# A change to a kernel

A Trainium2 kernel in Tile for eight cores. Each change is traced through the code before it is run; then its result is given, and at the end why.

## The reference

~~~python
import math
import jax, jax.numpy as jnp
from jax import lax
import numpy as np
D_MODEL = 1024
BATCH = 1
SEQ = 512
DEPTH = 2
N_META = 16
EXPAND = 2
D_INNER = EXPAND * D_MODEL
GLA_HEADS = 4
GLA_DK = D_INNER // 2
GLA_DV = D_INNER
GLA_HK = GLA_DK // GLA_HEADS
GLA_HV = GLA_DV // GLA_HEADS
GLA_RANK = 16
GLA_TAU = 16.0
GLA_CHUNK = 64
GLA_PROJ = 2 * GLA_DK + GLA_DV + D_INNER + GLA_RANK
DIFF_HEAD_DIM = 128
DIFF_HEADS = D_INNER // (2 * DIFF_HEAD_DIM)
DIFF_PROJ = 4 * D_INNER
DIFF_QBLOCK = 128
REL_BUCKETS = 32
REL_MAX_EXACT = 16
REL_MAX_DIST = 128
EPS = 1e-6
N_GLA = (DEPTH + 1) // 2
N_DIFF = DEPTH // 2
kernel_name = "hybrid_gla_diffattn_meta_trunk"
def rmsnorm(x, g):
    xf = x.astype(jnp.float32)
    y = xf * lax.rsqrt(jnp.mean(xf * xf, axis=-1, keepdims=True) + EPS)
    return (y * g.astype(jnp.float32)).astype(x.dtype)
def head_rms(o):
    return o * lax.rsqrt(jnp.mean(o * o, axis=-1, keepdims=True) + EPS)
def gla_chunk(S, inp):
    q, k, v, lg = inp
    c = q.shape[2]
    b = jnp.cumsum(lg, axis=2)
    causal = jnp.tril(jnp.ones((c, c), dtype=bool))
    rel = b[:, :, :, None, :] - b[:, :, None, :, :]
    decay = jnp.exp(jnp.where(causal[:, :, None], rel, -jnp.inf))
    attn = jnp.einsum('bhid,bhjd,bhijd->bhij', q, k, decay)
    o = (jnp.einsum('bhij,bhjv->bhiv', attn, v)
         + jnp.einsum('bhid,bhdv->bhiv', q * jnp.exp(b), S))
    b_last = b[:, :, -1:, :]
    S_new = (jnp.exp(b_last[:, :, 0, :])[..., None] * S
             + jnp.einsum('bhjd,bhjv->bhdv', k * jnp.exp(b_last - b), v))
    return S_new, o
def gla_branch(xn, w_in, w_gate_up, b_gate, gnorm, w_out):
    B, L, _ = xn.shape
    f32 = jnp.float32
    proj = xn @ w_in
    q, k, v, z, g_lr = jnp.split(
        proj, [GLA_DK, 2 * GLA_DK, 2 * GLA_DK + GLA_DV, 2 * GLA_DK + GLA_DV + D_INNER], axis=-1)
    lg = jax.nn.log_sigmoid((g_lr @ w_gate_up + b_gate).astype(f32)) / GLA_TAU
    def heads(t, hd):
        return t.astype(f32).reshape(B, L, GLA_HEADS, hd).transpose(0, 2, 1, 3)
    q = heads(q, GLA_HK) * (GLA_HK ** -0.5)
    k, lg, v = heads(k, GLA_HK), heads(lg, GLA_HK), heads(v, GLA_HV)
    S0 = jnp.zeros((B, GLA_HEADS, GLA_HK, GLA_HV), f32)
    S1, o_meta = gla_chunk(S0, (q[:, :, :N_META], k[:, :, :N_META],
                                v[:, :, :N_META], lg[:, :, :N_META]))
    n_chunks = (L - N_META) // GLA_CHUNK
    def chunks(t):
        t = t[:, :, N_META:]
        return jnp.moveaxis(t.reshape(B, GLA_HEADS, n_chunks, GLA_CHUNK, t.shape[-1]), 2, 0)
    _, o_real = lax.scan(gla_chunk, S1, (chunks(q), chunks(k), chunks(v), chunks(lg)))
    o_real = jnp.moveaxis(o_real, 0, 2).reshape(B, GLA_HEADS, L - N_META, GLA_HV)
    o = jnp.concatenate([o_meta, o_real], axis=2)
    o = head_rms(o.transpose(0, 2, 1, 3)).reshape(B, L, D_INNER) * gnorm.astype(f32)
    y = jax.nn.silu(z.astype(f32)) * o
    return (y.astype(xn.dtype) @ w_out)
def t5_bucket(n):
    nf = jnp.maximum(n, 1).astype(jnp.float32)
    large = REL_MAX_EXACT + (jnp.log(nf / REL_MAX_EXACT)
                             / math.log(REL_MAX_DIST / REL_MAX_EXACT)
                             * (REL_BUCKETS - REL_MAX_EXACT)).astype(jnp.int32)
    large = jnp.minimum(large, REL_BUCKETS - 1)
    return jnp.where(n < REL_MAX_EXACT, n, large)
def diff_branch(xn, w_in, lam_vecs, gnorm, w_out, rel_table, lambda_init):
    B, L, _ = xn.shape
    H, d = DIFF_HEADS, DIFF_HEAD_DIM
    f32 = jnp.float32
    proj = xn @ w_in
    q, k, v, z = jnp.split(proj, 4, axis=-1)
    lv = lam_vecs.astype(f32)
    lam = jnp.exp(jnp.sum(lv[0] * lv[1])) - jnp.exp(jnp.sum(lv[2] * lv[3])) + lambda_init
    n_blocks = -(-L // DIFF_QBLOCK)
    Lp = n_blocks * DIFF_QBLOCK
    pad = ((0, 0), (0, Lp - L), (0, 0))
    q = jnp.pad(q.astype(f32), pad).reshape(B, n_blocks, DIFF_QBLOCK, H, 2, d)
    q_blocks = q.transpose(1, 0, 3, 4, 2, 5)
    kh = jnp.pad(k.astype(f32), pad).reshape(B, Lp, H, 2, d).transpose(0, 2, 3, 1, 4)
    vh = jnp.pad(v.astype(f32), pad).reshape(B, Lp, H, 2 * d).transpose(0, 2, 1, 3)
    table = rel_table.astype(f32)
    kpos = jnp.arange(Lp, dtype=jnp.int32)
    scale = d ** -0.5
    def block(args):
        qb, start = args
        qpos = start + jnp.arange(DIFF_QBLOCK, dtype=jnp.int32)
        dist = qpos[:, None] - kpos[None, :]
        bias = jnp.moveaxis(table[t5_bucket(jnp.maximum(dist, 0))], -1, 0)
        s = jnp.einsum('bhpqd,bhpkd->bhpqk', qb, kh) * scale + bias[None, :, None]
        s = jnp.where(dist >= 0, s, -jnp.inf)
        p = jax.nn.softmax(s, axis=-1)
        a = p[:, :, 0] - lam * p[:, :, 1]
        return jnp.einsum('bhqk,bhkv->bhqv', a, vh)
    starts = jnp.arange(n_blocks, dtype=jnp.int32) * DIFF_QBLOCK
    o = lax.map(block, (q_blocks, starts))
    o = o.transpose(1, 0, 3, 2, 4).reshape(B, Lp, H, 2 * d)[:, :L]
    o = head_rms(o) * gnorm.astype(f32) * (1.0 - lambda_init)
    y = jax.nn.silu(z.astype(f32)) * o.reshape(B, L, D_INNER)
    return (y.astype(xn.dtype) @ w_out)
def setup_float32(seed: int = 0) -> dict:
    key = jax.random.key(0)
    ks = jax.random.split(key, 16)
    nrm = jax.random.normal
    f32 = jnp.float32
    return {
        "x": nrm(ks[0], (BATCH, SEQ, D_MODEL), f32),
        "meta": nrm(ks[1], (N_META, D_MODEL), f32),
        "g_norm": 1.0 + 0.02 * nrm(ks[2], (DEPTH, D_MODEL), f32),
        "gla_w_in": nrm(ks[3], (N_GLA, D_MODEL, GLA_PROJ), f32) * D_MODEL ** -0.5,
        "gla_w_gate_up": nrm(ks[4], (N_GLA, GLA_RANK, GLA_DK), f32) * GLA_RANK ** -0.5,
        "gla_b_gate": 0.1 * nrm(ks[5], (N_GLA, GLA_DK), f32),
        "gla_gnorm": 1.0 + 0.02 * nrm(ks[6], (N_GLA, D_INNER), f32),
        "gla_w_out": nrm(ks[7], (N_GLA, D_INNER, D_MODEL), f32) * D_INNER ** -0.5,
        "diff_w_in": nrm(ks[8], (N_DIFF, D_MODEL, DIFF_PROJ), f32) * D_MODEL ** -0.5,
        "diff_lam": 0.1 * nrm(ks[9], (N_DIFF, 4, DIFF_HEAD_DIM), f32),
        "diff_gnorm": 1.0 + 0.02 * nrm(ks[10], (N_DIFF, 2 * DIFF_HEAD_DIM), f32),
        "diff_w_out": nrm(ks[11], (N_DIFF, D_INNER, D_MODEL), f32) * D_INNER ** -0.5,
        "rel_bias": 0.5 * nrm(ks[12], (REL_BUCKETS, DIFF_HEADS), f32),
        "g_final": 1.0 + 0.02 * nrm(ks[13], (D_MODEL,), f32),
    }
def reference_float32(x, meta, g_norm, gla_w_in, gla_w_gate_up, gla_b_gate, gla_gnorm, gla_w_out,
              diff_w_in, diff_lam, diff_gnorm, diff_w_out, rel_bias, g_final):
    B = x.shape[0]
    h = jnp.concatenate([jnp.broadcast_to(meta.astype(x.dtype)[None], (B, N_META, D_MODEL)), x], axis=1)
    gi = 0
    di = 0
    for i in range(DEPTH):
        hn = rmsnorm(h, g_norm[i])
        if i % 2 == 0:
            y = gla_branch(hn, gla_w_in[gi], gla_w_gate_up[gi], gla_b_gate[gi],
                           gla_gnorm[gi], gla_w_out[gi])
            gi += 1
        else:
            lambda_init = 0.8 - 0.6 * math.exp(-0.3 * i)
            y = diff_branch(hn, diff_w_in[di], diff_lam[di], diff_gnorm[di], diff_w_out[di],
                            rel_bias, lambda_init)
            di += 1
        h = h + y.astype(h.dtype)
    return rmsnorm(h[:, N_META:], g_final)
_drawn_inputs = setup_float32
def setup_float32(seed=0):
    import zlib
    import numpy as np
    out = dict(_drawn_inputs(seed))
    spreads = {}
    factors = {'gla_gnorm': 4.768, 'diff_gnorm': 8.0, 'g_final': 2.746}
    for name, (base, spread) in spreads.items():
        noise = np.random.default_rng([zlib.crc32(name.encode()), seed]).standard_normal(out[name].shape)
        drawn = base * np.exp(spread * noise) if base else spread * noise
        out[name] = __import__('jax').numpy.asarray(drawn.astype(out[name].dtype))
    for name, factor in factors.items():
        out[name] = (out[name] * factor).astype(out[name].dtype)
    return out
def setup_inputs():
    return {k: jnp.asarray(v).astype(jnp.bfloat16) for k, v in setup_float32(0).items()}
def reference(**inputs):
    out = reference_float32(**{k: v.astype(jnp.float32) for k, v in inputs.items()})
    return jax.tree.map(lambda v: v.astype(jnp.bfloat16), out)
~~~

## The kernel

This version passes the check below. Parts that the changes do not touch are left out, as marked.

~~~python
import math
import numpy as np
import ml_dtypes
from concourse import mybir
import concourse.bass as bass
from concourse.replica_groups import get_cc_xor_peer_info
AF = mybir.ActivationFunctionType
OP = mybir.AluOpType
AX = mybir.AxisListType
BF = mybir.dt.bfloat16
F32 = mybir.dt.float32
U16 = mybir.dt.uint16
L = 528
TN = [16, 128, 128, 128, 128]
# ... lines 15 to 21 left out
ARRIVE = dict(xr1=3.1, xr0=3.1, small=3.9, xr2=5.2, vecs=3.1, vecb=5.3, wv=7.2, xr3=8.0, wq=9.4, xr4=10.2, wz=11.8,
              wk=13.3, wup=13.4, big=14.5, wo=16.1, f32c=16.3, eme=16.3, wk1=17.9, wv1=19.5, relb=19.5, oh=19.6, wq1=21.2,
# ... lines 24 to 58 left out
def _consts():
    p = np.arange(128)[:, None]
    c = np.arange(128)[None, :]
    ident = (p == c).astype(np.float32)
# ... lines 63 to 66 left out
    small = np.concatenate([ident, ones, sel, sel4], axis=1)
# ... lines 68 to 91 left out
class Graph:
    HOP = {"P": 0.17, "A": 0.19, "V": 0.17, "D": 0.0}
    def __init__(self):
        self.nodes, self.writers, self.cls, self.caps, self.ext = [], {}, {}, {}, {}
        self.order = {}
        self.bias = 0.0
    def pool(self, cls, tiles):
        self.caps[cls] = [(0.0, t) for t in tiles]
    ORDERED = ("E", "uq", "uk", "ps", "ms", "p", "dd", "aT")
    def buf(self, key, cls):
        if key not in self.cls:
# ... lines 103 to 117 left out
    def wants(self, n):
        ks = [k for k in n["w"] if k in self.cls]
        if n["eng"] == "P":
            for s in n["succ"]:
                ks += [k for k in self.nodes[s]["w"] if k in self.cls and k not in ks and self.cls[k] != "bank"]
        return ks
    def run(self, B):
        N = self.nodes
# ... lines 126 to 132 left out
        free_t = {"P": 0.0, "A": 0.0, "V": 0.0, "D": 0.0}
        done, left, plan, seen = {}, set(range(len(N))), [], {}
        while left:
            cand = []
            for i in left:
# ... lines 138 to 141 left out
                for d in n["deps"]:
                    same = N[d]["eng"] == n["eng"]
                    t = max(t, done[d] + (0.06 if same and n["eng"] != "P" else 0.0 if same else self.HOP[N[d]["eng"]]))
                for k in n["r"]:
                    t = max(t, self.ext.get(k, 0.0))
                    if self.cls.get(k) == "bank" and k in seen and seen[k][0] != n["eng"]:
# ... lines 148 to 151 left out
                for k in self.wants(n):
                    if k not in B:
                        c = self.cls[k]
                        j = need.get(c, 0)
                        fl = self.caps[c]
# ... lines 157 to 163 left out
            assert cand, "no buffer left: " + str({c: len(v) for c, v in self.caps.items() if not v}) + str([k for k in B if k in self.cls and self.cls[k] == "bank" and uses[k]])
            t0 = min(c[0] for c in cand)
            e = N[min(cand)[2]]["eng"]
            t, _, i = min((c for c in cand if N[c[2]]["eng"] == e and c[0] <= t0 + 0.05), key=lambda c: c[1])
            n = N[i]
            for k in self.wants(n):
                if k not in B:
                    fl = self.caps[self.cls[k]]
# ... lines 172 to 174 left out
            end = t + n["cost"] * (1.5 if n["eng"] == "P" and t < 11.0 else 1.0)
# ... lines 176 to 179 left out
            for k in n["r"]:
                if self.cls.get(k) == "bank":
# ... lines 182 to 185 left out
            for k in set(n["r"]) | set(n["w"]):
                if k in uses:
                    uses[k].discard(i)
                    if not uses[k]:
                        self.caps[self.cls[k]].append((max(done[j] for j in done if k in N[j]["r"] or k in N[j]["w"]) + 0.17, B[k]))
# ... lines 191 to 193 left out
def _act(n):
    return 0.06 + n / 1200.0
def _dve(n, rate=1):
    return 0.07 + n / (960.0 * rate)
def kernel(tc, ins, outs):
    nc = tc.nc
    V, S, P, T, SY = nc.vector, nc.scalar, nc.gpsimd, nc.tensor, nc.sync
# ... lines 201 to 205 left out
    d_eme = nc.inline_tensor(c_eme, name="cs_eme")
    d_oh = nc.inline_tensor(c_oh, name="cs_oh")
    d_toep = nc.dram_tensor("toep", [128 * 383], BF)
    G8 = [list(range(8))]
    g = Graph()
    B = {}
    ALL = list(range(NT))
    REAL = [1, 2, 3, 4]
    pool_cm = tc.sbuf_pool(name="sb", bufs=1)
    ps_cm = tc.psum_pool(name="ps", bufs=1)
    with pool_cm as sb, ps_cm as psp:
        def pool(cls, n, shape, dt):
            g.pool(cls, [sb.tile(shape, dt, name=f"{cls}_{i}") for i in range(n)])
        g.pool("bank", [psp.tile([128, 512], F32, name=f"bank{i}") for i in range(8)])
        pool("xn", 2, [128, 1024], BF)
        pool("junk", 2, [128, 1024], BF)
        pool("sg", 3, [128, 288], F32)
        pool("ab", 3, [128, 128], F32)
        pool("E", 2, [128, 9 * 128], BF)
        pool("uq", 3, [128, 8 * 128], BF)
# ... lines 226 to 232 stand in the diff
        pool("sr", 2, [128, 16], BF)
        pool("hs", 2, [128, 8, 32], BF)
        pool("hg", 2, [128, 8, 32], F32)
        pool("hn", 4, [128, 256], BF)
        pool("p", 4, [128, L], BF)
        pool("dd", 2, [128, 256], BF)
        pool("aT", 2, [128, 640], BF)
        pool("ob", 2, [32, 1024], BF)
        pool("st", 48, [128, 8], F32)
        small = sb.tile([128, 274], BF, name="small")
        ident = small[:, 0:128]
        ones = small[:, 128:256]
        sel = small[:, 256:272]
        sel4 = small[:, 272:274]
        big = sb.tile([128, 9 * 128 + 7 * 64], BF, name="big")
        Wd = big[:, 0:1152].rearrange("p (l t) -> p l t", l=9)
        mmask = big[:, 1152:1600]
        f32c = sb.tile([128, 144], BF, name="f32c")
        eme = sb.tile([128, 18], BF, name="eme")
        vecs = sb.tile([16, 128], BF, name="vecs")
        vecb = sb.tile([12, 128], BF, name="vecb")
        vT = sb.tile([128, 28], F32, name="vT")
        g0T, g1T, gfT = vT[:, 0:8], vT[:, 8:16], vT[:, 20:28]
        gg = sb.tile([128, 2], F32, name="gg")
        xr = [sb.tile([n, 1024], BF, name=f"xr{i}") for i, n in enumerate(TN)]
        xT = sb.tile([128, 8, L], BF, name="xT")
        wvg = sb.tile([128, 8, 272], BF, name="wvg")
# ... lines 260 to 266 stand in the diff
        relb = sb.tile([33, 1], BF, name="relb")
# ... lines 268 to 274 stand in the diff
        PR = [sb.tile([n, 48 if n == 16 else 576 + i * 128], BF, name=f"PR{i}") for i, n in enumerate(TN)]
        sT = sb.tile([128, 2, L], BF, name="sT")
        vt = [sb.tile([128, 256], BF, name=f"vt{i}") for i in ALL]
        lg = [sb.tile([128, 128], BF, name=f"lg{i}") for i in ALL]
        tot = [sb.tile([128, 1], F32, name=f"tot{i}") for i in ALL]
        kc = {i: sb.tile([128, TO[i - 1]], BF, name=f"kc{i}") for i in (2, 3, 4)}
        h1T = sb.tile([128, 8, 64], F32, name="h1T")
        k1T = sb.tile([128, 2, L], BF, name="k1T")
        v1 = [sb.tile([128, 256], BF, name=f"v1{i}") for i in ALL]
        s1T = sT
        lam = sb.tile([128, 1], F32, name="lam")
        bhi = sb.tile([128, 383], BF, name="bhi")
        bm = sb.tile([128, 256], BF, name="bm")
        R = [sb.tile([n, 1026], BF, name=f"R{i}") for i, n in enumerate(TN)]
        x1T = [sb.tile([128, 8 * n], BF, name=f"x1T{i}") for i, n in enumerate(TN)]
        R2 = {i: sb.tile([128, 1024], BF, name=f"RR{i}") for i in REAL}
        og = {i: sb.tile([128, 1024], BF, name=f"og{i}") for i in REAL}
        clock, issue = [0.0], [0.6]
        def load(key, dst, src_, nbytes):
            SY.dma_start(out=dst, in_=src_)
            issue[0] += 0.38
            clock[0] = max(clock[0], issue[0] + 0.2) + max(nbytes / 332e3, 0.02)
            g.ext[key] = max(g.ext.get(key, 0.0), clock[0] + 0.95)
        S.dma_start(out=vecs[0:16, :], in_=ins["g_norm"][:, :].rearrange("l (k p) -> (l k) p", p=128))
        pid_t = P.partition_id()
        P.dma_start(out=wvg[:, :, 0:256], in_=ins["gla_w_in"][0, :, bass.ds(pid_t * 256 + 2048, 256)].rearrange(
            "(k p) c -> p k c", p=128))
        S.preload_act_table_set("natural_log_exp_and_others")
        S.dma_start(out=vecb[0:2, :], in_=ins["gla_gnorm"][0, :].rearrange("(k p) -> k p", p=128))
        S.dma_start(out=vecb[2:4, :], in_=ins["diff_gnorm"][0, :].rearrange("(k p) -> k p", p=128))
        S.dma_start(out=vecb[4:12, :], in_=ins["g_final"][:].rearrange("(k p) -> k p", p=128))
        g.ext["vecs"], g.ext["vecb"], g.ext["wv"] = 3.0, 5.3, 7.2
        load("xr1", xr[1][:], ins["x"][0, 0:128, :], 262144)
        load("xr0", xr[0][:], ins["meta"][:, :], 32768)
        load("small", small[:], d_small[:, :], 70000)
        load("xr2", xr[2][:], ins["x"][0, 128:256, :], 262144)
        win = ins["gla_w_in"]
        win1 = ins["diff_w_in"]
        load("wv", wvg[:, :, 256:272], win[0, :, 6144:6160].rearrange("(k p) c -> p k c", p=128), 150000)
        load("xr3", xr[3][:], ins["x"][0, 256:384, :], 262144)
        pid = SY.partition_id()
        issue[0] += 1.6
        def wload(k, src_, off):
            w = W[k][:]
            load(k, w, src_[0, :, off].rearrange("(k p) c -> p k c", p=128), 2048 * w.shape[2])
        wload("wq", win, bass.ds(pid * 128, 128))
        load("xr4", xr[4][:], ins["x"][0, 384:512, :], 262144)
        wload("wz", win, bass.ds(pid * 256 + 4096, 256))
        wload("wk", win, bass.ds(pid * 128 + 1024, 128))
        load("wup", wup[0:16, :], ins["gla_w_gate_up"][0, :, :], 4096)
        load("wup", wup[16:17, :], ins["gla_b_gate"][0:1, :], 256)
        load("big", big[:], d_big[:, :], 409600)
        load("wo", wo[:], ins["gla_w_out"][0, :, :].rearrange("(k p) c -> p k c", p=128), 524288)
        load("f32c", f32c[:], d_f32[:, :], 36864)
        load("eme", eme[:], d_eme[bass.ds(pid, 1), :, :].rearrange("o p c -> (o p) c"), 4608)
        wload("wk1", win1, bass.ds(pid * 256 + 2048, 256))
        wload("wv1", win1, bass.ds(pid * 256 + 4096, 256))
        load("relb", relb[0:32, :], ins["rel_bias"][:, :], 64)
        load("oh", oh[:], d_oh[:, :], 25000)
        wload("wq1", win1, bass.ds(pid * 256, 256))
        wload("wz1", win1, bass.ds(pid * 256 + 6144, 256))
        load("wo1", wo1[:], ins["diff_w_out"][0, :, :].rearrange("(k p) c -> p k c", p=128), 524288)
        load("lamv", lamv[:], ins["diff_lam"][0, :, :].unsqueeze(0).to_broadcast([128, 4, 128]), 131072)
# ... lines 338 to 344 stand in the diff
            b = B[key][:]
            return b if dt == F32 else b.bitcast(BF)
        def node(eng, cost, fn, r=(), w=(), pre=0.0, lat=0.0, **cls):
            for k, c in cls.items():
                g.buf(w[int(k[1:])], c)
            g.add(eng, cost, fn, r, w, pre, lat)
        def rms(key, src_key, src_fn, n, np_, w):
            def f1():
                S.activation(B[key][0:np_, 0:w] if w <= 8 else B[key][0:np_, 0:w], src_fn(), AF.Ln, scale=1.0 / n,
                             bias=epst[0:np_, :])
                S.activation(B[key][0:np_, 0:w], B[key][0:np_, 0:w], AF.Exp, scale=-0.5)
            node("A", 0.28, f1, [src_key], [key], b0="st32" if w > 8 else "st")
        pool("st32", 4, [128, 32], F32)
        def silu(pfx, src_key, dsts, src_fn, w, mul, wkey):
            k = pfx + "sg"
            t = lambda: B[k][:, 0:w]
            node("V", _dve(w), lambda: V.tensor_scalar(t(), src_fn(), -40.0, None, OP.max), [src_key], [k], b0="sg")
            prev = [k]
            for j, kw in enumerate((dict(scale=-1.0), dict(bias=1.0), dict(scale=-1.0))):
                kj = f"{k}{j}"
                node("A", _act(w), lambda kw=kw, j=j: S.activation(t(), t(), AF.Ln if j == 1 else AF.Exp, **kw),
# ... lines 366 to 368 left out
        for key, src_, a, b in (("vp", vecs, 0, 16), ("vq", vecb, 16, 28)):
            node("P", 0.05, lambda key=key, src_=src_, m=b - a: T.transpose(bk(key, BF)[:, 0:m], src_[:, :], ident[0:m, 0:m]),
                 ["small", "vecs" if a == 0 else "vecb"], [key], b0="bank")
            node("V", 0.1, lambda key=key, a=a, b=b: V.tensor_copy(vT[:, a:b], bk(key, BF)[:, 0:b - a]), [key],
                 ["vT" if a == 0 else "vU"])
        node("V", 0.08, lambda: V.tensor_scalar(gg[:], vT[:, 18:20], 1.0 - LAMBDA_INIT, None, OP.mult), ["vU"], ["gg"])
        CH = [(0, 144, (0, 1)), (144, 128, (2,)), (272, 128, (3,)), (400, 128, (4,))]
        def norm_x(i):
            n = TN[i]
            tl = f"{i}"
            def a():
                S.activation(B["junk" + tl][0:n, :], xr[i][:], AF.Square, accum_out=B["ssq" + tl][0:n, 0:1])
# ... lines 381 to 384 left out
            node("V" if on_v else "A", 1.2 if on_v else 1.05, av if on_v else a, ["xr" + tl], ["ssq" + tl, "junk" + tl],
                 b0="st", b1="junk")
            rms("r0" + tl, "ssq" + tl, lambda: B["ssq" + tl][0:n, 0:1], 1024, n, 1)
            node("V", 0.45, lambda: V.tensor_scalar(B["xn" + tl][0:n, :], xr[i][:], B["r0" + tl][0:n, 0:1], None, OP.mult),
                 ["xr" + tl, "r0" + tl], ["xn" + tl], b0="xn")
            for nm, ks in (("pt", range(6)), ("pu", (6, 7))):
                def b(nm=nm, ks=ks):
                    for j, k in enumerate(ks):
                        T.transpose(bk(nm + tl, BF)[:, j * 128:j * 128 + n], B["xn" + tl][0:n, k * 128:(k + 1) * 128],
                                    ident[0:n, 0:n])
                node("P", _pe(*[n] * len(ks)), b, ["small", "xn" + tl], [nm + tl], b0="bank")
            def c():
                V.tensor_tensor(out=xT[:, 0:6, TO[i]:TO[i] + n],
                                in0=bk("pt" + tl, BF).rearrange("p (k t) -> p k t", k=8)[:, 0:6, 0:n],
                                in1=g0T[:, 0:6].unsqueeze(2).to_broadcast([128, 6, n]), op=OP.mult)
            node("V", _dve(6 * n), c, ["pt" + tl, "vT"], ["xT" + tl])
            def d():
                for j, k in enumerate((6, 7)):
                    S.mul(xT[:, k, TO[i]:TO[i] + n], bk("pu" + tl, BF)[:, j * 128:j * 128 + n], g0T[:, k:k + 1])
            node("A", 2 * _act(n), d, ["pu" + tl, "vT"], ["xT" + tl])
        def proj_v(i):
            n = TN[i]
            key = f"pv{i}"
            def a():
                if i == 0:
                    for d in range(2):
                        for k in range(8):
                            T.matmul(bk(key)[:, 288 + d * n:288 + (d + 1) * n], lhsT=wvg[:, k, d * 128:(d + 1) * 128],
                                     rhs=xT[:, k, 0:n], start=k == 0, stop=k == 7)
                c0 = 256 if i == 0 else 0
                for k in range(8):
# ... lines 416 to 423 stand in the diff
            if i == 0:
                meta_v(vt[0], lambda: bk(key)[:, 288:320], [key], "vt0")
            else:
                node("A", _act(256), lambda: S.copy(vt[i][0:n, :], bk(key)[0:n, 0:256]), [key], [f"vt{i}"])
        def meta_v(dst, src_, r, w):
            node("A", _act(32), lambda: S.copy(B[w + "m"][:], src_()), r, [w + "m"], b0="mv")
            def a():
                for d in range(2):
                    T.transpose(bk(w + "n", BF)[0:16, d * 128:(d + 1) * 128], B[w + "m"][:, d * 16:(d + 1) * 16], ident)
            node("P", 0.14, a, [w + "m", "small"], [w + "n"], b0="bank")
            node("A", _act(256), lambda: S.copy(dst[0:16, :], bk(w + "n", BF)[0:16, 0:256]), [w + "n"], [w])
        def gates(i):
            n = TN[i]
            key, ka = f"gx{i}", f"ab{i}"
            node("P", _pe(128), lambda: T.matmul(bk(key)[0:n, 0:128], lhsT=glr[:, TO[i]:TO[i] + n], rhs=wup[:],
                                                 start=True, stop=True), [f"glr{i}", "wup"], [key], b0="bank")
            ab = lambda: B[ka][0:n, :]
            node("A", _act(128), lambda: S.activation(ab(), bk(key)[0:n, 0:128], AF.Abs), [key], [ka], b0="ab")
            node("A", _act(128), lambda: S.activation(ab(), ab(), AF.Exp, scale=-1.0), [ka], [ka + "e"])
            node("A", _act(128), lambda: S.activation(ab(), ab(), AF.Ln, bias=1.0), [ka, ka + "e"], [ka + "l"])
            node("V", _dve(128), lambda: V.scalar_tensor_tensor(
                out=lg[i][0:n, :], in0=bk(key)[0:n, 0:128], scalar=0.0, in1=ab(), op0=OP.min, op1=OP.subtract),
                [key, ka, ka + "l"], [f"lg{i}"])
        def proj_qk(c):
            o, wd, ts = CH[c]
            for nm in ("q", "k"):
                key = f"p{nm}{c}"
                def a(nm=nm, key=key):
                    for k in range(8):
                        T.matmul(bk(key)[:, 0:wd], lhsT=W["w" + nm][:, k, :], rhs=xT[:, k, o:o + wd], start=k == 0,
                                 stop=k == 7)
                node("P", _pe(*[wd] * 8), a, ["w" + nm] + [f"xT{i}" for i in ts], [key], b0="bank")
            node("A", _act(wd), lambda: S.mul(qT[:, o:o + wd], bk(f"pq{c}")[:, 0:wd], 1.0 / 16.0), [f"pq{c}"], [f"q{c}"])
            node("V", _dve(wd), lambda: V.tensor_copy(kT[:, o:o + wd], bk(f"pk{c}")[:, 0:wd]), [f"pk{c}"], [f"k{c}"])
        def proj2(key, w, c):
            o, wd, ts = CH[c]
            def a():
                for d in range(2):
                    for k in range(8):
                        T.matmul(bk(key)[:, d * wd:(d + 1) * wd], lhsT=W[w][:, k, d * 128:(d + 1) * 128],
                                 rhs=xT[:, k, o:o + wd], start=k == 0, stop=k == 7)
            node("P", _pe(*[wd] * 16), a, [w] + [f"xT{i}" for i in ts], [key], b0="bank")
# ... lines 466 to 476 left out
        Ev = lambda i: B[f"E{i}"][:, 0:9 * TN[i]].rearrange("p (l t) -> p l t", l=9)
        UQ = lambda i: B[f"uq{i}"][:, 0:8 * TN[i]].rearrange("p (l t) -> p l t", l=8)
        UK = lambda i: B[f"uk{i}"][:, 0:8 * TN[i]].rearrange("p (l t) -> p l t", l=8)
        def decay(i):
            n = TN[i]
            for a0, a1 in ((0, 4), (4, 8), (8, 9)):
                key = f"pd{i}{a0}"
                w = (a1 - a0) * n
                node("P", _pe(w), lambda a0=a0, a1=a1, key=key, w=w: T.matmul(
                    bk(key)[:, 0:w], lhsT=lg[i][0:n, :], rhs=Wd[0:n, a0:a1, 0:n], start=True, stop=True),
                    [f"lg{i}", "big"], [key], b0="bank")
                node("A", _act(w), lambda a0=a0, a1=a1, key=key, w=w: S.activation(
                    Ev(i)[:, a0:a1, :], bk(key)[:, 0:w].rearrange("p (l t) -> p l t", l=a1 - a0),
                    AF.Exp, scale=1.0 / 16.0), [key], [f"E{i}", f"E{i}_{a0}"], b0="E")
        def scale_qk(i):
            n = TN[i]
# ... lines 493 to 495 left out
                node("V", _dve(8 * n, 2), lambda U=U, a0=a0, src_=src_: V.tensor_tensor(
                    out=U(i), in0=Ev(i)[:, a0:a0 + 8, :], in1=src_[:, o:o + n].unsqueeze(1).to_broadcast([128, 8, n]),
                    op=OP.mult), [f"E{i}", f"E{i}_0", f"E{i}_4", f"E{i}_8", dep], [key], b0=key[:2])
            if 0 < i < 4:
                node("V", 0.08, lambda: V.tensor_copy(tot[i][:], Ev(i)[:, 0, n - 1:n]), [f"E{i}", f"E{i}_0"], [f"tot{i}"])
# ... lines 501 to 508 left out
        def gram(i):
            n = TN[i]
# ... lines 511 to 514 left out
            l0 = levs[0]
            nl = len(levs) * h
            kd, kg, ks, kp = f"dg{i}", f"gp{i}", f"so{i}", f"ps{i}"
            ps = lambda a, b: B[kp][0:n, a:b]
            node("P", _pe(n), lambda: T.matmul(bk(kd)[0:n, 0:n], lhsT=kT[:, o:o + n], rhs=qT[:, o:o + n],
                                               start=True, stop=True), [f"q{c}", f"k{c}"], [kd], b0="bank")
            node("V", _dve(n), lambda: V.tensor_tensor(out=ps(0, n), in0=bk(kd)[0:n, 0:n],
                                                       in1=ident[0:n, 0:n], op=OP.mult), [kd], [kp], b0="ps")
            def b():
                for l in levs:
                    s = LEV[l]
                    rhs = UQ(i)[:, l + 1, :].rearrange("p (b two s) -> p b two s", two=2, s=s)[:, :, 1, :]
                    T.matmul(bk(kg)[0:n, (l - l0) * h:(l - l0 + 1) * h], lhsT=UK(i)[:, l, :], rhs=rhs, start=True, stop=True)
            node("P", _pe(*[h] * len(levs)), b, [f"uq{i}", f"uk{i}"], [kg], b0="bank")
            def m():
                f3 = lambda x: x.rearrange("p (l t) -> p l t", t=h)
                V.tensor_tensor(out=f3(ps(n, n + nl)), in0=f3(bk(kg)[0:n, 0:nl]),
                                in1=mmask[0:n, :].rearrange("p (l t) -> p l t", l=7)[:, l0:7, 0:h], op=OP.mult)
            node("V", _dve(nl), m, [kg, "big"], [kp], b0="ps")
            if i:
# ... lines 535 to 540 stand in the diff
                def e():
                    S.copy(B[kp][0:16, 576:704], bk(ks)[0:16, 0:n])
                    if i > 1:
                        S.copy(B[kp][:, 704:576 + i * n], bk(ks)[:, n:i * n])
                node("A", _act(n) + (_act((i - 1) * n) if i > 1 else 0), e, [ks], [kp], b0="ps")
            w = 48 if i == 0 else 576 + i * 128
            def x():
                src_ = B[kp][0:n, 0:w]
                for arm in tc.SwitchCoreId([mybir.EngineType.Pool], n=128):
                    peer = get_cc_xor_peer_info(arm.logical, 1)
                    cc.remote_dma(PR[i][:], src_, remote_sem=cs[18 + i], pid=peer.peer_pid, routing_id=peer.peer_routing_id,
                                  dma_engine_mask=peer.peer_dma_mask)
                inc = bin(peer.peer_dma_mask).count("1")
                cc.wait_inc(cs[18 + i], inc, acquire=[PR[i][:]])
            node("D", w / 1500.0, x, [kp], [f"PR{i}"], pre=0.7, lat=0.4)
            node("V", _dve(w, 2), lambda: V.tensor_tensor(out=B[f"ms{i}"][0:n, 0:w], in0=B[kp][0:n, 0:w], in1=PR[i][:],
                                                         op=OP.add), [kp, f"PR{i}"], [f"ms{i}"], b0="ms")
        def gla_out(i):
            n = TN[i]
            h = n // 2
            c = chunk(i)
            levs = [l for l in range(7) if 2 * LEV[l] <= n]
            ko = f"o{i}"
            ms = lambda a, b, nj=n: B[f"ms{i}"][0:nj, a:b]
            def a():
                for d in range(2):
# ... lines 567 to 573 stand in the diff
                        s = LEV[l]
                        T.matmul(oc.rearrange("p (b two s) -> p b two s", two=2, s=s)[:, :, 1, :],
                                 lhsT=vt[i][0:n, cs_], rhs=ms(n + j * h, n + (j + 1) * h), start=False, stop=l == 6)
            node("P", _pe(*([n] * (2 * i + 2) + [h] * 14)), a,
                 [f"vt{J}" for J in range(i + 1)] + [f"ms{i}"], [ko], b0="bank")
            out_proj(i, 0, ko, f"s{c}", wo, "wo", R[i], i)
        def out_proj(i, layer, ko, skey, w, wkey, dst, sem):
            n = TN[i]
            o = TO[i]
            q = f"{layer}{i}"
            s_ = (sT, s1T)[layer]
            o3 = lambda: bk(ko)[:, 0:2 * n].rearrange("p (c t) -> p c t", c=2)
            t3 = lambda k: B[k][:, 0:2 * n].rearrange("p (c t) -> p c t", c=2)
            node("A", _act(2 * n), lambda: S.activation(t3("osq" + q), o3(), AF.Square), [ko], ["osq" + q], b0="y")
            node("V", _dve(2 * n), lambda: V.tensor_tensor(out=t3("y" + q), in0=o3(), in1=s_[:, :, o:o + n], op=OP.mult),
                 [ko, skey], ["y" + q], b0="y")
            def b():
                for c in range(2):
                    T.matmul(bk("sq" + q)[0:n, 0:1], lhsT=t3("osq" + q)[:, c], rhs=ones[:, 0:1], start=c == 0, stop=c == 1)
            node("P", 0.1, b, ["osq" + q], ["sq" + q], b0="bank")
# ... lines 594 to 604 left out
            for hf in range(2):
                key = f"pw{q}{hf}"
                def d(hf=hf, key=key):
                    for c in range(2):
                        T.matmul(bk(key)[0:n, :], lhsT=t3("y" + q)[:, c], rhs=w[:, c, hf * 512:(hf + 1) * 512],
                                 start=c == 0, stop=c == 1)
                node("P", _pe(512, 512), d, ["y" + q, wkey], [key], b0="bank")
                dst_ = lambda hf=hf: pb()[0:n, hf * 512:(hf + 1) * 512]
                src_ = lambda key=key: bk(key)[0:n, :]
                if layer == 0:
                    fn = (lambda dst_=dst_, src_=src_: S.copy(dst_(), src_())) if hf == 0 else \
                         (lambda dst_=dst_, src_=src_: V.tensor_copy(dst_(), src_()))
                else:
                    fn = (lambda dst_=dst_, src_=src_: S.mul(dst_(), src_(), B["r3" + q][0:n, 0:1])) if hf == 0 else \
                         (lambda dst_=dst_, src_=src_: V.tensor_scalar(dst_(), src_(), B["r3" + q][0:n, 0:1], None, OP.mult))
                node("A" if hf == 0 else "V", _act(512) if hf == 0 else _dve(512), fn, [key] + rk, ["Pb" + q], b0="Pb")
            def x():
                inc = cc.remote_dma_broadcast_einops(dst[:], pb()[0:n, 0:1026 - 2 * layer], remote_sem=cs[sem],
                                                     rearrange="R (S t) f -> S (R t) f")
                cc.wait_inc(cs[sem], inc, acquire=[dst[:]])
            node("D", 0.73 if n == 128 else 0.1, x, ["Pb" + q], [("R" if layer == 0 else "RR") + str(i)], pre=0.55, lat=0.3)
        def post(i):
            n = TN[i]
# ... lines 628 to 632 left out
            def a():
                for c in range(2):
                    T.matmul(bk("qs" + t)[0:n, 0:1], lhsT=fpm, rhs=R[i][:, 1024 + c:1025 + c], start=c == 0, stop=c == 1)
            node("P", 0.1, a, ["R" + t, "f32c"], ["qs" + t], b0="bank")
            rms("r1" + t, "qs" + t, lambda: bk("qs" + t)[0:n, 0:1], 512, n, 1)
            node("V", 0.09, lambda: V.tensor_scalar(B["sr" + t][0:n, 0:m], sl, B["r1" + t][0:n, 0:1], None, OP.mult),
                 ["r1" + t], ["sr" + t], b0="sr")
            h3 = lambda: bk("ph" + t)[:, 0:8 * m].rearrange("p (k t) -> p k t", k=8)
            def b():
                for k in range(8):
                    T.matmul(bk("ph" + t)[:, k * m:(k + 1) * m], lhsT=xr[i][:, k * 128:(k + 1) * 128], rhs=em,
                             start=True, stop=False)
                    T.matmul(bk("ph" + t)[:, k * m:(k + 1) * m], lhsT=R[i][:, k * 128:(k + 1) * 128],
                             rhs=B["sr" + t][0:n, 0:m], start=False, stop=True)
            node("P", 0.5, b, ["sr" + t, "eme", "R" + t], ["ph" + t], b0="bank")
            node("A", _act(8 * m), lambda: S.activation(B["hs" + t][:, :, 0:m], h3(), AF.Square), ["ph" + t], ["hs" + t],
                 b0="hs")
            node("V", _dve(8 * m), lambda: V.tensor_tensor(
                out=B["hg" + t][:, :, 0:m], in0=h3(), in1=g1T.unsqueeze(2).to_broadcast([128, 8, m]), op=OP.mult),
                ["ph" + t], ["hg" + t], b0="hg")
            tail_norm(m, t, "hs" + t, "hg" + t, True)
            def x():
                inc = cc.remote_dma_broadcast_einops(x1T[i][:].rearrange("p (r f) -> p r f", r=8), B["hn" + t][:, 0:8 * m],
                                                     remote_sem=cs[5 + i], repeat="R p f -> S p R f")
                cc.wait_inc(cs[5 + i], inc, acquire=[x1T[i][:]])
            node("D", 0.73 if n == 128 else 0.1, x, ["hn" + t], ["x1T" + t], pre=0.55, lat=0.3)
            if i:
                node("A", _act(8 * m), lambda: S.copy(h1T[:, :, (i - 1) * 16:i * 16], h3()), ["ph" + t], ["h1T" + t])
        def tail_norm(m, t, ks, kg, tk):
            def c():
                for k in range(8):
                    T.matmul(bk("p2" + t)[:, 0:m], lhsT=ones, rhs=B[ks][:, k, 0:m], start=k == 0, stop=k == 7)
            node("P", 0.25, c, [ks], ["p2" + t], b0="bank")
# ... lines 666 to 668 left out
            node("V", _dve(8 * m), lambda: V.tensor_tensor(
                out=dst(), in0=B[kg][:, :, 0:m],
                in1=B["r2" + t][:, 0:m].unsqueeze(1).to_broadcast([128, 8, m]), op=OP.mult),
                ["r2" + t, kg], ["hn" + t], b0="hn")
        def prep():
            node("V", 0.6, lambda: V.tensor_tensor(
                out=B["lp"][:, 0:256].rearrange("p (a b) -> p a b", a=2), in0=lamv[:, 0:4:2, :], in1=lamv[:, 1:4:2, :],
                op=OP.mult), ["lamv"], ["lp"], b0="sg")
            node("V", 0.35, lambda: V.tensor_reduce(
                out=B["ls"][:, 0:2], in_=B["lp"][:, 0:256].rearrange("p (a b) -> p a b", a=2), axis=AX.X, op=OP.add),
                ["lp"], ["ls"], b0="st")
            node("A", 0.1, lambda: S.activation(B["ls"][:, 0:2], B["ls"][:, 0:2], AF.Exp), ["ls"], ["lse"])
# ... lines 681 to 684 left out
            node("V", 0.1, lambda: V.tensor_copy(relw[:], relb[:].to_broadcast([33, 128])), ["relb"], ["relw"])
            node("P", 0.2, lambda: T.matmul(bk("pbias")[:, 0:383], lhsT=relw[:], rhs=oh[:], start=True, stop=True),
                 ["relw", "oh"], ["pbias"], b0="bank")
            node("A", _act(383), lambda: S.copy(bhi[:], bk("pbias")[:, 0:383]), ["pbias"], ["bhi"])
# ... lines 689 to 693 left out
        def proj1(i):
            n = TN[i]
# ... lines 696 to 699 left out
            def qkz(nm):
                def a():
                    for c in range(2):
                        for k in range(8):
                            T.matmul(bk(nm + "b" + t)[:, c * n:(c + 1) * n], lhsT=W["w" + nm + "1"][:, k, c * 128:(c + 1) * 128],
                                     rhs=xk[k], start=k == 0, stop=k == 7)
                node("P", _pe(*[n] * 16), a, ["x1T" + t, "w" + nm + "1"], [nm + "b" + t], b0="bank")
            qkz("k")
            node("A", _act(2 * n), lambda: S.copy(k1T[:, :, o:o + n], two("kb" + t)), ["kb" + t], ["k1" + t])
            if i:
                qkz("q")
                node("V", _dve(2 * n), lambda: V.tensor_scalar(q1T[:, :, o:o + n], two("qb" + t), scale, None, OP.mult),
                     ["qb" + t], ["q1" + t])
            def v():
                if i == 0:
                    for d in range(2):
                        for k in range(8):
                            T.matmul(bk("vb" + t)[:, d * n:(d + 1) * n], lhsT=W["wv1"][:, k, d * 128:(d + 1) * 128],
                                     rhs=xk[k], start=k == 0, stop=k == 7)
                    return
                for k in range(8):
                    T.matmul(bk("vb" + t)[0:n, 0:256], lhsT=xk[k], rhs=W["wv1"][:, k, :], start=k == 0, stop=k == 7)
            node("P", 0.48 if i == 0 else _pe(*[256] * 8), v, ["x1T" + t, "wv1"], ["vb" + t], b0="bank")
            if i == 0:
                meta_v(v1[0], lambda: bk("vb0")[:, 0:32], ["vb0"], "v10")
            else:
                node("A", _act(256), lambda: S.copy(v1[i][0:n, :], bk("vb" + t)[0:n, 0:256]), ["vb" + t], ["v1" + t])
# ... lines 727 to 733 left out
        def scores(i):
# ... lines 735 to 739 left out
            for j in range(2):
                st = f"st{i}{j}"
                sk = [f"sc{i}{j}{si}" for si in range(len(segs))]
                for si, (a, b) in enumerate(segs):
                    ba = max(a, o - 128, 0)
                    c0 = ba - (o - 128)
                    def f(si=si, a=a, b=b, ba=ba, c0=c0, j=j, sk=sk):
                        sp = bk(sk[si])
                        T.matmul(sp[:, 0:b - a], lhsT=q1T[:, j, o:o + n], rhs=k1T[:, j, a:b], start=True, stop=False)
                        T.matmul(sp[:, ba - a:b - a], lhsT=ident, rhs=bm[:, c0:c0 + b - ba], start=False, stop=True)
                    node("P", _pe(b - a, b - ba), f, ["q1" + t, "bm"] + [f"k1{J}" for J in range(i + 1)], [sk[si]], b0="bank")
                    node("V", _dve(b - a), lambda si=si, a=a, b=b, st=st, sk=sk: V.tensor_reduce(
                        out=B[st][:, si:si + 1], in_=bk(sk[si])[:, 0:b - a], axis=AX.X, op=OP.max, negate=True),
                        [sk[si]], [st], b0="st")
                if len(segs) > 1:
                    node("V", 0.08, lambda st=st: V.tensor_tensor(
                        out=B[st][:, 0:1], in0=B[st][:, 0:1], in1=B[st][:, 1:2], op=OP.min), [st], [st + "m"])
                else:
                    g.writers[st + "m"] = g.writers[st]
                for si, (a, b) in enumerate(segs):
                    node("A", _act(b - a), lambda si=si, a=a, b=b, st=st, sk=sk, j=j: S.activation(
                        B[f"pr{i}{j}"][:, a:b], bk(sk[si])[:, 0:b - a], AF.Exp, bias=B[st][:, 0:1],
                        accum_out=B[st][:, 4 + si:5 + si]), [sk[si], st, st + "m"], [f"pr{i}{j}", st + "x"], b0="p")
                def rec(st=st, j=j):
                    s = B[st]
                    if len(segs) > 1:
                        V.tensor_tensor(out=s[:, 4:5], in0=s[:, 4:5], in1=s[:, 5:6], op=OP.add)
                    V.reciprocal(s[:, 6:7], s[:, 4:5])
                    if j:
                        V.tensor_scalar(B[f"dd{i}"][:, 128:256], ident, s[:, 6:7], lam[:], OP.mult, OP.mult)
                    else:
                        V.tensor_scalar(B[f"dd{i}"][:, 0:128], ident, s[:, 6:7], None, OP.mult)
                node("V", 0.3, rec, [st, st + "x"] + (["lam"] if j else []), [f"dd{i}"], b0="dd")
        def attend(i):
            n = 128
            t = f"{i}"
            nb = i + 1
            grp = [(0, min(nb, 4))] + ([(4, nb)] if nb > 4 else [])
            for gi, (a, b) in enumerate(grp):
# ... lines 779 to 785 stand in the diff
                node("P", _pe(*[n] * (2 * (b - a))), f, [f"pr{i}0", f"pr{i}1", f"dd{i}"], [key], b0="bank")
                if a == 0:
                    node("A", _act(n), lambda key=key: S.copy(B["aT" + t][0:16, 0:n], bk(key)[0:16, 0:n]), [key],
                         ["aT" + t], b0="aT")
                    a = 1
                a0 = 0 if gi == 0 else 4
                eng = "V" if gi == 1 or i == 1 else "A"
                node(eng, _act((b - a) * n), lambda a=a, b=b, key=key, a0=a0, eng=eng: (S.copy if eng == "A" else V.tensor_copy)(
                    B["aT" + t][:, a * n:b * n], bk(key)[:, (a - a0) * n:(b - a0) * n]), [key], ["aT" + t], b0="aT")
            ko = f"oo{i}"
# ... lines 796 to 802 stand in the diff
            out_proj(i, 1, ko, "s1" + t, wo1, "wo1", R2[i], 9 + i)
        def final(u, tiles):
            m = 16 * len(tiles)
            t = f"f{u}"
            for e, i in enumerate(tiles):
                def a(i=i, e=e):
                    for k in range(8):
                        T.matmul(bk("ph" + t)[:, k * m + e * 16:k * m + e * 16 + 16], lhsT=R2[i][:, k * 128:(k + 1) * 128],
                                 rhs=sel, start=True, stop=True)
                node("P", 0.25, a, [f"RR{i}"], ["ph" + t], b0="bank")
            h0 = (tiles[0] - 1) * 16
            kt = lambda x: x.rearrange("p (k t) -> p k t", k=8)
            node("V", _dve(8 * m), lambda: V.tensor_tensor(
                out=B["h2" + t][:, :, 0:m], in0=kt(bk("ph" + t)[:, 0:8 * m]), in1=h1T[:, :, h0:h0 + m], op=OP.add),
                ["ph" + t] + [f"h1T{i}" for i in tiles], ["h2" + t], b0="h2")
            node("A", _act(8 * m), lambda: S.activation(B["hs" + t][:, :, 0:m], B["h2" + t][:, :, 0:m], AF.Square),
                 ["h2" + t], ["hs" + t], b0="hs")
            node("V", _dve(8 * m), lambda: V.tensor_tensor(
                out=kt(B["hn" + t][:, 0:8 * m]), in0=B["h2" + t][:, :, 0:m],
                in1=gfT.unsqueeze(2).to_broadcast([128, 8, m]), op=OP.mult), ["h2" + t], ["hn" + t], b0="hn")
            def c():
                for k in range(8):
                    T.matmul(bk("p2" + t)[0:m, 0:1], lhsT=B["hs" + t][:, k, 0:m], rhs=ones[:, 0:1], start=k == 0, stop=k == 7)
            node("P", 0.25, c, ["hs" + t], ["p2" + t], b0="bank")
            rms("r2" + t, "p2" + t, lambda: bk("p2" + t)[0:m, 0:1], 1024, m, 1)
            for q in range(2):
                def b(q=q):
                    for k in range(4):
                        kk = q * 4 + k
                        T.transpose(bk(f"po{t}{q}", BF)[0:m, k * 128:(k + 1) * 128], B["hn" + t][:, kk * m:(kk + 1) * m], ident)
                node("P", 0.3, b, ["hn" + t], [f"po{t}{q}"], b0="bank")
                dst = lambda q=q: B["ob" + t][0:m, q * 512:(q + 1) * 512]
                src_ = lambda q=q: bk(f"po{t}{q}", BF)[0:m, 0:512]
                if q == 0:
                    node("A", _act(512), lambda: S.mul(dst(0), src_(0), B["r2" + t][0:m, 0:1]),
                         [f"po{t}0", "r2" + t], ["ob" + t], b0="ob")
                else:
                    node("V", _dve(512), lambda: V.tensor_scalar(dst(1), src_(1), B["r2" + t][0:m, 0:1], None, OP.mult),
                         [f"po{t}1", "r2" + t], ["ob" + t], b0="ob")
            for e, i in enumerate(tiles):
                def x(e=e, i=i):
                    inc = cc.remote_dma_broadcast_einops(og[i][:], B["ob" + t][e * 16:e * 16 + 16, :], remote_sem=cs[13 + i],
                                                         repeat="R t f -> S (R t) f")
# ... lines 846 to 861 left out
        for i in ALL:
            g.bias = BIAS0[i]
            decay(i)
            scale_qk(i)
            gram(i)
            gla_out(i)
            post(i)
        for i in ALL:
            g.bias = BIAS1[i]
            proj1(i)
        for i in REAL:
            g.bias = BIAS1[i]
            scores(i)
            attend(i)
        for u, tiles in enumerate(((1, 2), (3,), (4,))):
            g.bias = BIASF[u]
            final(u, tiles)
        ET = mybir.EngineType
        cc_cm = tc.collective(
            replica_groups=G8, sems=23,
# ... lines 882 to 885 stand in the diff
~~~

## The check

Each version is built for the chip and then run in the instruction-level simulator with its race detector on. The run must end, and the outputs must be finite and agree with the reference within bounds. A version can fail by a data race, a semaphore race, a deadlock, NaN or inf, wrong values, a read of memory that it has not written, or a refusal by the build. The simulator fills memory that was never written with NaN and refuses most reads of bytes that still belong to an earlier tile. Tile gives a tile its slot at its first write; tiles of one tag take their slots in the order in which the code first writes them, while other ready work may be reordered; a deadlock over slots is found when the kernel is built.

## Change 1, to the kernel above

~~~diff
--- before.py
+++ after.py
@@ -226,7 +226,7 @@
         pool("uk", 4, [128, 8 * 128], BF)
         pool("ps", 2, [128, 1088], BF)
         pool("ms", 2, [128, 1088], BF)
-        pool("gt", 3, [128, 16], BF)
+        pool("gt", 3, [128, 128], BF)
         pool("mv", 2, [128, 32], BF)
         pool("y", 6, [128, 256], BF)
         pool("Pb", 3, [128, 1026], BF)
@@ -260,7 +260,8 @@
         W = {k: sb.tile([128, 8, 256], BF, name=k) for k in ("wz", "wq1", "wk1", "wv1", "wz1")}
         W["wq"] = sb.tile([128, 8, 128], BF, name="wq")
         W["wk"] = sb.tile([128, 8, 128], BF, name="wk")
-        wup = sb.tile([17, 128], BF, name="wup")
+        warm = sb.tile([128, 512], BF, name="warm")
+        wup = sb.tile([128, 128], BF, name="wup")
         wo = sb.tile([128, 2, 1024], BF, name="wo")
         wo1 = sb.tile([128, 2, 1024], BF, name="wo1")
         lamv = sb.tile([128, 4, 128], BF, name="lamv")
@@ -268,7 +269,7 @@
         relw = sb.tile([33, 128], BF, name="relw")
         oh = sb.tile([33, 383], BF, name="oh")
         epst = sb.tile([128, 1], F32, name="epst")
-        glr = sb.tile([17, L], BF, name="glr")
+        glr = sb.tile([128, L], BF, name="glr")
         qT = sb.tile([128, L], BF, name="qT")
         kT = sb.tile([128, L], BF, name="kT")
         q1T = sb.tile([128, 2, L], BF, name="q1T")
@@ -338,7 +339,16 @@
         g.ext.update(ARRIVE)
         V.memset(epst[:], EPS)
         P.memset(relb[32:33, :], 1.0)
-        P.memset(glr[:], 1.0)
+        V.memset(warm[:], 0.0)
+        P.memset(glr[:], 0.0)
+        P.memset(glr[0:17, :], 1.0)
+        P.memset(wup[:], 0.0)
+        P.memset(vt[0][:], 0.0)
+        P.memset(v1[0][:], 0.0)
+        for c in range(2):
+            P.memset(g.caps["aT"][c][1][:, 0:128], 0.0)
+        for c in range(3):
+            P.memset(g.caps["gt"][c][1][:], 0.0)
         for c in range(2):
             P.memset(g.caps["ps"][c][1][:, 576:704], 0.0)
         def bk(key, dt=F32):
@@ -416,8 +426,8 @@
                     T.matmul(bk(key)[0:n, c0:272], lhsT=xT[:, k, TO[i]:TO[i] + n], rhs=wvg[:, k, c0:272],
                              start=k == 0, stop=k == 7)
             node("P", 0.72 if i == 0 else _pe(*[272] * 8), a, ["wv", f"xT{i}"], [key], b0="bank")
-            node("A", _act(16), lambda: S.copy(B[f"gt{i}"][0:n, :], bk(key)[0:n, 256:272]), [key], [f"gt{i}"], b0="gt")
-            node("P", 0.07, lambda: T.transpose(bk(f"gu{i}", BF)[0:16, 0:n], B[f"gt{i}"][0:n, :], ident[0:n, 0:n]),
+            node("A", _act(16), lambda: S.copy(B[f"gt{i}"][0:n, 0:16], bk(key)[0:n, 256:272]), [key], [f"gt{i}"], b0="gt")
+            node("P", 0.07, lambda: T.transpose(bk(f"gu{i}", BF)[:, 0:n], B[f"gt{i}"][0:n, :], ident[0:n, 0:n]),
                  [f"gt{i}", "small"], [f"gu{i}"], b0="bank")
             node("V", _dve(n), lambda: V.tensor_copy(glr[0:16, TO[i]:TO[i] + n], bk(f"gu{i}", BF)[0:16, 0:n]), [f"gu{i}"],
                  [f"glr{i}"])
@@ -535,6 +545,7 @@
                 def s_():
                     for J in range(i):
                         nj = TN[J]
+                        nj = 128 if i >= 3 else TN[J]
                         lh = UK(i - 1)[:, 7, :] if J == i - 1 else kc[i][:, TO[J]:TO[J] + nj]
                         T.matmul(bk(ks)[0:nj, J * n:(J + 1) * n], lhsT=lh, rhs=UQ(i)[:, 0, :], start=True, stop=True)
                 node("P", _pe(*[n] * i), s_, [f"uq{i}", f"uk{i-1}"] + ([f"kc{i}"] if i >= 2 else []), [ks], b0="bank")
@@ -567,7 +578,7 @@
                     cs_ = slice(d * 128, (d + 1) * 128)
                     oc = bk(ko)[:, d * n:(d + 1) * n]
                     for J in range(i):
-                        T.matmul(oc, lhsT=vt[J][0:TN[J], cs_], rhs=ms(576 + J * n, 576 + (J + 1) * n, TN[J]),
+                        T.matmul(oc, lhsT=vt[J][:, cs_], rhs=ms(576 + J * n, 576 + (J + 1) * n),
                                  start=J == 0, stop=False)
                     T.matmul(oc, lhsT=vt[i][0:n, cs_], rhs=ms(0, n), start=i == 0, stop=False)
                     for j, l in enumerate(levs):
@@ -779,7 +790,7 @@
                 key = f"at{i}{gi}"
                 def f(a=a, b=b, key=key):
                     for J in range(a, b):
-                        nj = TN[J]
+                        nj = 128
                         for j in range(2):
                             T.matmul(bk(key)[0:nj, (J - a) * n:(J - a + 1) * n], lhsT=B[f"pr{i}{j}"][:, TO[J]:TO[J] + nj],
                                      rhs=B[f"dd{i}"][:, j * 128:(j + 1) * 128], start=j == 0, stop=j == 1)
@@ -796,7 +807,7 @@
             def av():
                 for c in range(2):
                     for J in range(nb):
-                        nj = TN[J]
+                        nj = 128
                         T.matmul(bk(ko)[:, c * n:(c + 1) * n], lhsT=v1[J][0:nj, c * 128:(c + 1) * 128],
                                  rhs=B["aT" + t][0:nj, J * n:(J + 1) * n], start=J == 0, stop=J == i)
             node("P", _pe(*[n] * (2 * nb)), av, ["aT" + t] + [f"v1{J}" for J in range(nb)], [ko], b0="bank")
@@ -882,4 +893,6 @@
             shared_outs=[t[:] for t in R + PR + list(R2.values()) + list(og.values()) + x1T])
         with cc_cm as cc, tc.manual_schedule(engines={ET.PE, ET.Activation, ET.DVE}):
             cs = list(cc.sems)
+            for _ in range(10):
+                T.matmul(g.caps["bank"][7][1][:], lhsT=warm[:, 0:128], rhs=warm[:], start=True, stop=True)
             g.run(B)
~~~

### Trace

1. The hunks in order.
   - Pool `gt`: three buffers grow from [128, 16] to [128, 128] BF.
   - `warm` [128, 512] BF is new, and `wup` grows from 17 to 128 partitions.
   - `glr` grows from 17 to 128 partitions.
   - Memsets are added: `warm` on V; on P `glr` (all 0, then rows 0:17 to 1), `wup`, `vt[0]`, `v1[0]`, `aT` columns 0:128 (two buffers) and `gt` (three buffers).
   - `proj_v`: the copy writes `gt[0:n, 0:16]`, and the transpose now gives 128 rows in `gu{i}`.
   - `gram`: `nj` becomes 128 when `i >= 3`.
   - `gla_out`: the cross-tile matmul contracts over 128 rows for every J.
   - `attend`: `nj = 128` in both matmul loops.
   - Tail: ten matmuls from `warm` into `bank[7]`.

2. `gt` and its transpose. The wide read is `B[f"gt{i}"][0:n, :]`, 128 columns. Columns 0:16 come from the `S.copy`. Columns 16:128 come from `P.memset(g.caps["gt"][c][1][:], 0.0)`, which runs over all three buffers while `caps` still holds them, before `g.run(B)`. No printed line writes those columns later. At i=0 the input is [16, 128], the identity is [16, 16] and the output is [128, 16]; at i=4 all are 128 wide. The output is `bk(..., BF)[:, 0:n]`: even counts from column 0, so the pair-wise 2-byte transpose writes described in the Trainium skill's PSUM page land at their own addresses. Closed.

3. `glr`. Both memsets are in code order on P and overlap, so Tile orders them: rows 0:17 end at 1 and rows 17:128 at 0. Later `V.tensor_copy(glr[0:16, ...])` fills rows 0:16 for each tile, row 16 stays 1 for the bias, and `gates` reads `glr[:, TO[i]:TO[i]+n]`, all written. Core k of GpSimd serves partitions 16k to 16k+15 in both memsets, so each byte has its two writes on one core. Closed.

4. `wup`. Who writes it, and in which order? The loads stand earlier in the function:
   `load("wup", wup[0:16, :], ins["gla_w_gate_up"][0, :, :], 4096)` and
   `load("wup", wup[16:17, :], ins["gla_b_gate"][0:1, :], 256)`.
   Does `load` only record the transfer for later? Its body calls `SY.dma_start(out=dst, in_=src_)` at once, so both DMAs are traced at that point. They precede `load("lamv", ...)`, which is followed by `g.ext.update(ARRIVE)` and then the memset block. In that block stands `P.memset(wup[:], 0.0)`, over all 128 rows, rows 0:17 included.

5. What does Tile do with that order? It tracks write-after-write by the order in which the code traces accesses. The memset on P therefore waits for both DMAs and then writes zero. It is not a race, since the dependency is generated, and it cannot be moved in front of the loads. Is there a later reload? Apart from its time in `ARRIVE`, `wup` is named in the printed code only in the allocation, the two loads, the memset and `gates`. The neighbouring `relb` is different: `P.memset(relb[32:33, :], 1.0)` touches row 32 while its load fills rows 0:32. So `gates` reads a `wup` that is all zeros.

6. Consequence in `gates`. `T.matmul(bk(key)[0:n, 0:128], lhsT=glr[...], rhs=wup[:])` yields 0 for every token and channel. Then Abs gives 0, Exp gives 1, Ln with bias 1 gives 0.693, and `min(0, 0) - 0.693` stores `lg = -0.693` everywhere. The reference has `log_sigmoid(g_lr @ w_gate_up + b_gate)`, whose argument has a spread near 1 (unit-variance `g_lr`, weights scaled by 16^-0.5, bias 0.1), so its values average near -0.8 and vary from channel to channel by several tenths. Both are divided by 16.

7. Is the difference small enough to hide? One step decays by about 0.05, so the state remembers some 20 tokens. Over 15 tokens the mean offset is about 0.11/16 × 15 ≈ 0.1 in the exponent, and the random part is about 0.5/16 × √15 ≈ 0.12. Decay weights are then off by 10 % or more, at random over channels, and head normalisation removes only a common factor. `gla_gnorm` carries the factor 4.768, so this branch is large beside the residual, and its error passes into layer 1 and the output. All values stay finite. The exact bounds of the check are not printed; an error of this order is far above bf16 rounding.

8. `vt[0]`, `ms` and `gla_out`. With J=0 the matmul reads `vt[0][0:128]`: rows 0:16 from `meta_v`, the others from the memset, which precedes in code order. The rhs `ms[0:128, 576:704]` is the sum of `ps` and `PR`. In `ps`, rows 16:128 of those columns are the old memset's zero; the S copy writes 0:16 only. The mask writes end at 128 + 7·64 = 576, and the second copy starts at 704. Zero times zero, finite. Closed.

9. `gram` with `nj = 128`. At i=3, J=0 reads `kc[3][:, 0:128]` out of 144 columns; at i=4 `kc[4][:, 0:128]` out of 272. At i=2, `kc[2]` has only 16 columns, and there `nj` stays `TN[0]` = 16. The extra PSUM rows 16:128 are not copied: the copy is `bk(ks)[0:16, 0:n]`. The fill of `kc` lies in lines left out; each later J already reads the rest of its range.

10. `attend`. For J=0, `pr[:, 0:128]` is within the 144 or more probability columns that even i=1 writes. The extra rows of the result are real numbers and only `[0:16, 0:n]` is copied to `aT`. Rows 16:128 of `aT` columns 0:128 hold the memset zeros: the second copy begins at a=1, column 128, and the second group at column 512. So both buffers keep those zeros through reuse. `v1[0]` is zero below row 16. The product over 128 rows equals that over 16. Closed.

11. Warm-up matmuls. `warm` is written whole by `V.memset` before they are traced. The output is [128, 512] FP32, 2 KiB, exactly one bank, N=512, all on the PE with `start=True`. Bank 7 belongs to no node before `g.run(B)`, and matmuls complete in program order. The next user's `start=True` clears the bits over the region it uses. Closed. Space grows by about 1 KiB for `warm`, 0.66 KiB for `gt` and none per partition for the taller tiles; the total cannot be formed from the printed lines.

12. Weighing. Every widened operand is written before its first read, the shapes are legal and no new access is unordered. One fault remains and it is met on every schedule: `P.memset(wup[:], 0.0)` is traced after the loads of the gate weights and bias, so the gates become a constant. The run should end with finite outputs that miss the reference. The forecast is wrong values, with the only doubt being how loose the bounds are.

Verdict before the run: it gives wrong values (chance of passing: 6 in 100).

### Result

The version gave wrong values.

~~~text
AssertionError: relative error 1.939572e-01 > 2e-2
assert 0.19395721304301988 < 0.02
~~~

## Trying a fix

Steps 4 to 6 found this fault: `P.memset(wup[:], 0.0)` erases both loads, and the error 1.939572e-01 against 2e-2 is the constant gate's. The zeros must precede the loads. A start at row 32 would leave rows 17:32 unwritten, so the memset itself moves.

~~~diff
--- before.py
+++ after.py
@@ -323,4 +323,5 @@
         wload("wz", win, bass.ds(pid * 256 + 4096, 256))
         wload("wk", win, bass.ds(pid * 128 + 1024, 128))
+        P.memset(wup[:], 0.0)
         load("wup", wup[0:16, :], ins["gla_w_gate_up"][0, :, :], 4096)
         load("wup", wup[16:17, :], ins["gla_b_gate"][0:1, :], 256)
@@ -343,5 +344,4 @@
         P.memset(glr[:], 0.0)
         P.memset(glr[0:17, :], 1.0)
-        P.memset(wup[:], 0.0)
         P.memset(vt[0][:], 0.0)
         P.memset(v1[0][:], 0.0)
~~~

Both loads now wait for the zeros and land on rows 0:16 and 16:17, while rows 17:128 stay 0 against the zeros of `glr`. The gates regain weights and bias. The instruction count and space are unchanged, and the memset waits for nothing on SY, so no cycle arises. `vt[0]`, `v1[0]`, `aT` and `gt` receive their data after their memsets. A second fault in left-out lines is the remaining risk, and a small one. Chance of passing: 92 in 100.

The patched version passed the check.

The pass confirms that `wup` keeps its gate data once the zeros come first. It does not prove any other hunk alone, and the patched version was not run on a chip. The patch cures the fault and keeps the taller, zero-filled tile. Both `wup` loads now wait for a Pool memset.

## Why change 1 failed

Tile keeps overlapping writes in the order in which the code traces them, so the last traced write decides what a later reader gets. The rule comes from Tile's dependency tracking. Before the change the two loads were the only printed writes of `wup`, on separate rows, so nothing could overwrite them. A chip would run the same ordered writes and get the same wrong gates (not run).

The trace in hindsight. The forecast was right, by the real cause. Steps 4 and 5 decided it, and step 6 carried the zeros to `lg`; all three hold.

Step 7 was an estimate, made without the bounds; the result settles that the error is nearly ten times the bound. The fill of `kc` in step 9 rested on left-out lines, and the space total in step 11 was left open. The patched version keeps those hunks and passed, so neither fails this check.

To carry over. When a tile is made taller and zero-filled so that a matmul can read all its rows, check that a memset which also covers the rows that carry data stands in the code before their load, since Tile keeps overlapping writes in code order. A memset of the other rows alone may stand on either side of it.
